# A change to a kernel

A Trainium2 kernel in raw Bass. Each change is traced through the code before it is run; then its result is given, and at the end why.

## The inputs

From the reference program:

~~~python
D_MODEL = 1024
BATCH = 1
SEQ = 256
DEPTH = 1
GRID_W = 64
CTX_LEN = 256
RMS_EPS = 1e-6
SHORT_CONV = 3
D_HYENA = 512
HYENA_ORDER = 2
HYENA_EMB_BANDS = 16
HYENA_EMB_DIM = 1 + 2 * HYENA_EMB_BANDS
HYENA_FILTER_HIDDEN = 64
HYENA_DECAY_TARGET = 1e-2
HYENA_MIN_DECAY = math.log(HYENA_DECAY_TARGET) / 1.5
HYENA_MAX_DECAY = math.log(HYENA_DECAY_TARGET) / 0.3
MLSTM_HEADS = 4
MLSTM_HEAD_DIM = 128
D_MLSTM = MLSTM_HEADS * MLSTM_HEAD_DIM
MLSTM_CHUNK = 128
N_BRANCHES = 2
HY_COLS = (HYENA_ORDER + 1) * D_HYENA
ML_COLS = 4 * D_MLSTM
GATE_COLS = 4 * MLSTM_HEADS
MERGE_COLS = N_BRANCHES * D_MODEL
ML_START = HY_COLS
GATE_START = ML_START + ML_COLS
MERGE_START = GATE_START + GATE_COLS
D_IN_PROJ = MERGE_START + MERGE_COLS
N_EXPERTS = 16
EC_CAPACITY_FACTOR = 2
D_FF_EXPERT = 2 * D_MODEL
DEPTH_2 = 2
HEAD_DIM = 64
ATTN_GROUPS = ((128, 1), (512, 4), (2048, 16))
N_GROUPS = len(ATTN_GROUPS)
HEADS_PER_GROUP = 6
N_ATTN_HEADS = N_GROUPS * HEADS_PER_GROUP
def setup_inputs(seed=0):
    out = dict(first_inputs(seed))
    for name, value in second_inputs(seed + 1).items():
        if name != "x":
            out[name + "_2"] = value
    return out
def setup_inputs(seed=0):
    import zlib
    import numpy as np
    out = dict(_drawn_inputs(seed))
    spreads = {}
    factors = {'b_ada': 3.164,
     'norm_mix_g': 8.0,
     'norm_ffn_g': 38.953,
     'hy_f_b1': 8.0,
     'hy_f_w2': 2.803,
     'hy_f_b2': 7.081,
     'hy_f_w3': 2.897,
     'ml_norm_g': 64.0,
     'rel_bias_2': 8.0,
     'b_in_2': 8.0,
     'ctx': 8.0,
     'c_ctx': 8.0,
     'b_in': 4.856,
     'ml_conv': 8.0,
     'w_branch_ml': 2.889,
     'final_norm_g': 2.704}
    for name, (base, spread) in spreads.items():
        noise = np.random.default_rng([zlib.crc32(name.encode()), seed]).standard_normal(out[name].shape)
        drawn = base * np.exp(spread * noise) if base else spread * noise
        out[name] = __import__('jax').numpy.asarray(drawn.astype(out[name].dtype))
    for name, factor in factors.items():
        out[name] = (out[name] * factor).astype(out[name].dtype)
    return out
~~~

## The kernel

This version passes the check below. Parts that the changes do not touch are left out, as marked.

~~~python
from contextlib import ExitStack
import numpy as np
import concourse.bass as bass
from concourse import mybir
F32 = mybir.dt.float32
F32R = mybir.dt.float32r
ACT = mybir.ActivationFunctionType
ALU = mybir.AluOpType
AX = mybir.AxisListType
P = 128
T = 256
D = 1024
# ... lines 13 to 25 left out
EXPERTS, CAP, FF = 16, 32, 2048
# ... lines 27 to 48 left out
    def add(self, name, n, engines="V"):
        self.first[name] = len(self.engine)
        for i in range(n):
            e = engines[i % len(engines)]
            self.per[e] += 1
            self.engine.append(e)
            self.count.append(self.per[e])
# ... lines 56 to 67 left out
def norm_units(units, name, turned, early):
# ... lines 69 to 71 left out
    units.add(f"{name}.last", 1, "V")
    units.freed_before(units.at(name, early), units.at(f"{name}.last"))
# ... lines 74 to 112 left out
def plan_units():
# ... lines 114 to 157 left out
    u.add("cols", 1)
# ... lines 159 to 169 left out
    u.add("bc5", 2, "A")
# ... lines 171 to 177 left out
        u.add(f"brl{c}", 1)
    u.add("yo1", 2)
    u.add("brl3", 1)
    for c in range(4):
        u.add(f"brh{c}", 1)
    u.add("shiftrow", 1)
    u.add("out1", 3)
    u.add("h2T.0", 2, "A")
    u.add("out1.last", 1)
# ... lines 187 to 192 stand in the diff
def kernel_program(nc, a, k, out):
    U = plan_units()
    with ExitStack() as ctx:
        def sb(name, cols, rows=P):
            return ctx.enter_context(nc.sbuf_tensor(name + "_sb", [rows, cols], F32))
        def sem(name):
            return ctx.enter_context(nc.semaphore(name))
        bank = [ctx.enter_context(nc.psum_tensor(f"bank{i}", [P, 512], F32)) for i in range(8)]
        arena_r = {}
        with ExitStack() as places:
            def part_tensor(name, cols):
                return places.enter_context(nc.sbuf_tensor(name + "_parts", [P, cols], F32R))
# ... lines 205 to 218 left out
        sm = sb("sm", 640)
# ... lines 220 to 222 left out
        def region(off, *dims):
            n = int(np.prod(dims))
            v = arena[:, off:off + n]
            if len(dims) == 2:
                return v.rearrange("p (a b) -> p a b", a=dims[0])
            if len(dims) == 3:
                return v.rearrange("p (a b c) -> p a b c", a=dims[0], b=dims[1])
            if len(dims) == 4:
                return v.rearrange("p (a b c d) -> p a b c d", a=dims[0], b=dims[1], c=dims[2])
            return v
# ... lines 233 to 235 left out
        x3 = x[:].rearrange("p (t d) -> p t d", t=2)
# ... lines 237 to 285 left out
        fnorm = region(16048, D)
        acc = region(21552, 2, D)
        sgs = region(23616, 2, P)
        sgT = region(23872, T)
        xg = region(24128, KD, CAP)
        sact = region(24616, 512)
        hact = region(25128, 512)
        hTs = region(25640, 4, P)
        ysb = region(26152, T)
        affn = region(26408, 2, 16)
        rank = region(26440, 2, 2)
# ... lines 297 to 302 stand in the diff
        qka = region(0, 18, T)
        va = region(4608, 2, AH * AD)
        relB = region(6912, AH, T)
        qkr = region(11520, 16, T)
        vr = region(15616, 2, 2048)
        sc = region(19712, 9, P)
        vbias_a = region(19712, AH * AD)
        rm = region(20864, 2, 2, T)
        pT = region(22016, 9, P)
# ... lines 312 to 382 left out
        names = """x_landed ctx_landed pack_b_landed pack_ac_landed tables_landed sin1_landed sin2_landed w3_landed
# ... lines 384 to 386 left out
            y_spec z_folded half_dft_landed merged_ready bc_diag dve_step act_step var_ready sqrt_ready unit_done freed_act
            freed_dve rel_saved rel_ready moe_landed xn2_ready x1_ready aff_ready rank_ready sel_ready
            row_masked row_spread gathered slots_used xg_copied xg_scaled sg_copied hact a_read hT_evac
            sgT_evac y_evac scat_done acc_done lay_landed vr_landed ln1_landed ln2_landed hi_ready
            lo_ready x_hi out_saved y_ready exp_done x_done yr_ready sc_ready
# ... lines 392 to 394 left out
        expert_landed = [sem(f"expert{i}_landed") for i in range(XRING)]
# ... lines 396 to 418 left out
        def in_slots(c0, *last):
            first = len(slots)
            for i, (unit, j) in enumerate(last):
# ... lines 422 to 454 left out
        PER_EXPERT = 12
        N_POST = N_PRE + PER_EXPERT * EXPERTS
# ... lines 457 to 479 left out
        for l in range(DEPTH_2):
# ... lines 481 to 501 left out
            for i in range(2):
                add_chunks(("mixo", l), a["w_out_2"][l], 512 * i, 512, U.at(f"mixo{l}", 1) if i == 0 else U.at(f"mixo{l}.last"))
# ... lines 504 to 508 left out
            for i in range(NF // 2):
                src = a["w_ffn_down_2"][l][2 * P * i:2 * P * (i + 1)].rearrange("(k p) c -> p k c", p=P)
                add_half(("down", l), src, U.at(f"down{l}.last"), i < NF // 2 - 1)
# ... lines 512 to 531 left out
        def wait_emptied(eng, name, n=None):
            last = {}
# ... lines 534 to 544 left out
        def _(sp):
# ... lines 546 to 560 left out
            for n, (parts, last) in enumerate(slots):
                if n >= RING:
# ... lines 563 to 567 left out
                    sp.wait_ge(s["unit_done"], slots[n - RING][1] + 1)
                load(n, parts)
                if n == S_ADA[0, 1]:
                    sp.dma_start(win.rearrange("p a b c -> p (a b c)"), k["win"]).then_inc(s["win_landed"], 16)
                    sp.dma_start(x3, a["x"][0].rearrange("(t p) d -> p t d", p=P)).then_inc(s["x_landed"], 16)
                if n == S_KC:
                    sp.dma_start(ctxn, a["ctx"][0].rearrange("(t p) d -> p t d", p=P)).then_inc(s["ctx_landed"], 16)
            sp.wait_ge(s["unit_done"], U.at("brh3") + 1)
# ... lines 576 to 579 left out
            sp.wait_ge(s["unit_done"], U.at("out1", 1) + 1)
            expert_load(0, 3)
            expert_load(0, 4)
            sp.wait_ge(s["unit_done"], U.at("out1.last") + 1)
            for c in range(5, XRING):
                expert_load(0, c)
            with sp.Fori(0, EXPERTS - 2, 2) as e:
                for c in range(XRING, XRING + 2 * PER_EXPERT):
                    sp.wait_ge(s["slots_used"], e * PER_EXPERT + (c - XRING + 1))
                    expert_load(e + c // PER_EXPERT, c % PER_EXPERT, c)
            for c in range(XRING, 2 * PER_EXPERT):
                sp.wait_ge(s["slots_used"], (EXPERTS - 2) * PER_EXPERT + c - XRING + 1)
                expert_load(EXPERTS - 2 + c // PER_EXPERT, c % PER_EXPERT, c)
            for n, (src, _, _, _) in enumerate(halves):
                if n < RING:
                    sp.wait_ge(s["slots_used"], EXPERTS * PER_EXPERT - XRING + EXPERT_RING[n] + 1)
                elif halves[n - RING][3]:
                    sp.wait_ge(s["slots_used"], EXPERTS * PER_EXPERT + halves[n - RING][3])
                else:
                    sp.wait_ge(s["unit_done"], halves[n - RING][2] + 1)
                sp.dma_start(half(n)[0], src).then_inc(half_landed[n % RING], 16)
                for l in range(DEPTH_2):
                    i = n - half_at["va", l] - RING
                    if n == (RING - 1 if l == 0 else half_at["ff", 0] + RING + 3):
                        if l == 0:
                            sp.wait_ge(s["slots_used"], EXPERTS * PER_EXPERT)
# ... lines 606 to 624 left out
            for i in range(4):
                t, h = divmod(i, 2)
                sp.wait_ge(s["y_ready"], i + 1)
                sp.dma_start(out[0, t * P:(t + 1) * P, 512 * h:512 * h + 512],
                             x3[:, t, 512 * h:512 * h + 512]).then_inc(s["out_saved"], 16)
# ... lines 630 to 632 left out
        def _(pool):
# ... lines 634 to 643 left out
            pool.wait_ge(s["unit_done"], U.at("filt6", 1) + 1)
# ... lines 645 to 648 left out
            def low_parts(m0, m1):
                for m in range(m0, m1):
# ... lines 651 to 653 left out
                    for q in range(4):
                        c = slice(512 * q, 512 * q + 512)
# ... lines 656 to 659 left out
            pool.wait_ge(s["unit_done"], U.at("num3.1") + 1)
            for dst, src in ((ltmask.rearrange("p t s -> p (t s)"), k["ltmask"]), (iota, k["iota"]),
                             (w_router, a["w_router"][0].rearrange("(p k) c -> p k c", p=P)),
                             (fnorm, spread_row(a["final_norm_g"], 0, D))):
# ... lines 664 to 670 left out
        def _(act):
            A = nc.scalar
            chain = [0]
            def link(ins):
                chain[0] += 1
                ins.then_inc(s["act_step"], 1)
                act.wait_ge(s["act_step"], chain[0])
            def take(name, i=0):
                u = U.at(name, i)
                assert U.engine[u] == "A", name
                act.wait_ge(s["unit_done"], u + 1)
                return bank[u % 8]
# ... lines 683 to 701 left out
            def ada_row(batch, i):
                b = take(f"ada{batch}.{i}")
                if batch:
                    act.wait_ge(s["unit_done"], U.at(f"adacol{batch - 1}", 3) + 1)
# ... lines 706 to 758 left out
            act.dma_start(rel_table, relbuf.unsqueeze(1).broadcast_to([AH, P, 384])).then_inc(s["rel_saved"], 16)
# ... lines 760 to 767 left out
            act.wait_ge(s["unit_done"], U.at("filtK", 7) + 1)
# ... lines 769 to 827 left out
            for h in range(HEADS):
# ... lines 829 to 832 left out
                for t in range(2):
                    b = take(f"inter{h}.{t}")
                    if h:
                        act.wait_ge(s["freed_dve"], U.count[U.at(f"num{h - 1}.{t}")])
# ... lines 837 to 841 left out
            def turned_rows(o):
                b = take(f"uT{o}", 0)
                if o:
                    act.wait_ge(s["unit_done"], U.at("uf0", 3) + 1)
# ... lines 846 to 849 left out
            for name, dst in (("bc2", bc2), ("bc5", bc5)):
# ... lines 851 to 861 left out
                high_part(S_OUT + i)
            act.wait_ge(s["unit_done"], U.at("brl3") + 1)
            for i in range(2):
                high_part(N_PRE + i)
            for t in range(2):
                for i in range(2):
                    give(A.copy(hT3[:, 4 * i:4 * i + 4, t * P:(t + 1) * P],
                                take(f"h2T.{t}", i)[:].rearrange("p (k t) -> p k t", k=4)))
            root(3, sm[:, 8:10], sm[:, 4:6])
# ... lines 871 to 884 stand in the diff
                    act.wait_ge(half_landed[n % RING], 16 * (n // RING + 1))
                    A.copy(half(n, ring_r)[1], half(n)[0]).then_inc(s["hi_ready"], 1)
                high_made[0] = max(high_made[0], count)
            root(4, sm[:, 8:10], sm[:, 4:6])
            nroot = [4]
            folds = [0]
            def take2(name, i=0):
                high_parts(halves_by(name, i) + AHEAD)
                return take(name, i)
            def set_aside(name, i, c=None):
                high_parts(halves_by(name, 2 * i + 1) + AHEAD)
                for j in range(2):
                    u, n = U.at(name, 2 * i + j), folds[0]
                    folds[0] += 1
                    act.wait_ge(s["unit_done"], u + 1)
                    if n >= 3:
                        act.wait_ge(s["folded"], n - 2)
                    A.activation(spare[:, n % 3], bank[u % 8][:, T:2 * T], ACT.Identity,
                                 bias=0.0 if c is None else colC[:, c + j:c + j + 1]).then_inc(s["spared"], 1)
            def take_folded(name, i=0, c=None):
# ... lines 905 to 908 left out
                return bank[u % 8]
# ... lines 910 to 912 left out
            def high_x(name, t):
                for i in range(2):
                    u = U.at(f"{name}.{t}", i)
                    act.wait_ge(s["unit_done"], u + 1)
                    A.copy(hTp[i][:, :, 0, t * P:(t + 1) * P],
                           bank[u % 8][:].rearrange("p (k t) -> p k t", k=4)).then_inc(s["x_hi"], 1)
# ... lines 919 to 929 left out
            for l in range(DEPTH_2):
# ... lines 931 to 955 left out
                for i in range(8):
                    b = take_folded(f"gr{l}.{i}", 0, l * P + E_GG + 2 * i)
                    if i >= 2:
                        act.wait_ge(s["freed_dve"], U.count[U.at(f"yrT{l}.{i - 2}")])
# ... lines 960 to 963 left out
                high_parts(halves_by(f"mixo{l}.last") + AHEAD)
# ... lines 965 to 968 left out
                for i in range(2, NF // 2):
                    b = take_folded(f"ffg{l}.{i}")
                    if i < 4:
                        act.wait_ge(s["freed_dve"], U.count[U.at(f"ffun{l}", i - 2)])
                    else:
                        act.wait_ge(s["freed_dve"], U.count[U.at(f"ffu{l}.{i - 2}")])
                    give(A.activation(gtmp[:, i % 2], b[:], ACT.Silu))
                    set_aside(f"ffu{l}.{i}", 0)
                high_parts(halves_by(f"down{l}.last") + AHEAD)
                norm_parts(f"xT{l + 1}" if l < DEPTH_2 - 1 else None)
        @block.vector
        def _(dve):
            V = nc.vector
            chain = [0]
            def link(ins):
                chain[0] += 1
                ins.then_inc(s["dve_step"], 1)
                dve.wait_ge(s["dve_step"], chain[0])
            def take(name, i=0):
                u = U.at(name, i)
                assert U.engine[u] == "V", name
                dve.wait_ge(s["unit_done"], u + 1)
                return bank[u % 8]
            def give(ins):
                ins.then_inc(s["freed_dve"], 1)
            def tt(o, i0, i1, op=ALU.mult):
                return V.tensor_tensor(o, i0, i1, op)
            def stt(o, i0, sc, i1, op0, op1):
                return V.scalar_tensor_tensor(o, i0, sc, i1, op0, op1)
# ... lines 998 to 1001 left out
            dve.wait_ge(s["freed_dve"], U.count[U.at("pack_b")])
            dve.sem_inc(s["cols_ready"], 1)
            def sine_arg(b, col, dst, tmp):
# ... lines 1005 to 1007 left out
                link(V.tensor_scalar(tmp, dst, 1 / (2 * np.pi), magic, ALU.mult, ALU.add))
                link(V.tensor_scalar(tmp, tmp, -magic, None, ALU.add))
                link(stt(dst, tmp, -c1, dst, ALU.mult, ALU.add))
                link(stt(dst, tmp, -c2, dst, ALU.mult, ALU.add))
# ... lines 1012 to 1015 left out
            dve.sem_inc(s["sin_arg1"], 1)
            dve.sem_inc(s["freed_dve"], 1)
# ... lines 1018 to 1024 left out
            dve.sem_inc(s["sin_arg2"], 1)
            dve.sem_inc(s["freed_dve"], 1)
            bn = sm[:, 64:64 + 48].rearrange("p (t h c) -> p t h c", t=4, h=2)
            def mean_square(src3, t0, n):
                for t in range(n):
                    for h in range(2):
                        ins = V.bn_stats(bn[:, t0 + t, h], src3[:, t, h * 512:(h + 1) * 512])
                    link(ins)
                    link(V.bn_aggr(sm[:, 16 + 2 * (t0 + t):18 + 2 * (t0 + t)], bn[:, t0 + t].rearrange("p h c -> p (h c)")))
# ... lines 1034 to 1038 left out
            def ada_row(batch, i):
                b = take(f"ada{batch}.{i}")
                if batch:
                    dve.wait_ge(s["unit_done"], U.at(f"adacol{batch - 1}", 3) + 1)
# ... lines 1043 to 1053 left out
            mean_square(x3, 0, 2)
            variance(0)
            dve.sem_inc(s["var_ready"], 1)
            filter_products("filt3", 3, 3)
            inv_root(1, sm[:, 4:6], sm[:, 8:10], sm[:, 12:14])
            for t in range(2):
                ins = V.tensor_scalar(xn[:, t], x3[:, t], sm[:, 12 + t:13 + t], None, ALU.mult)
# ... lines 1061 to 1065 left out
            dve.wait_ge(s["freed_dve"], U.count[U.at("reltab")])
            dve.sem_inc(s["rel_ready"], 1)
            ada_row(0, 3)
            def ada_columns(batch):
# ... lines 1070 to 1073 left out
                dve.wait_ge(s["freed_dve"], U.count[U.at(f"adacol{batch}", 3)])
                link(tt(adaT[:, c0:c0 + 16], adaT[:, c0:c0 + 16], colA[:, c0:c0 + 16].unsqueeze(2).broadcast_to([P, 16, 2]), ALU.add))
            def make_diag(chunk, dst, signal):
                for d in range(8):
                    ins = V.tensor_scalar(dst[:, d], ident[:], adaT[:, 8 * chunk + d, 0:1], None, ALU.mult)
                ins.then_inc(signal, 1)
            def gains(g0, j, r0, gc):
                link(stt(gcol[:, g0:g0 + 8], adaT[:, r0:r0 + 8, j], 1.0, colA[:, gc:gc + 8], ALU.add, ALU.mult))
# ... lines 1082 to 1084 left out
            dve.sem_inc(s["m_ready"], 1)
            def modulate(name, dst3, g0, src, sh0=0):
                for i in range(4):
                    if U.engine[U.at(name, i)] == "V":
                        b = take(name, i)
                        for j in range(2):
                            d = 2 * i + j
                            ins = V.tensor_scalar(dst3[:, d], b[:, j * T:(j + 1) * T], gcol[:, g0 + d:g0 + d + 1],
                                                  adaT[:, sh0 + d, src:src + 1], ALU.mult, ALU.add)
# ... lines 1094 to 1098 left out
            dve.sem_inc(s["ctx_var"], 1)
            dve.wait_ge(s["ctx_sqrt"], 1)
            link(V.reciprocal(sm[:, 14:16], sm[:, 10:12]))
            for t in range(2):
                ins = V.tensor_scalar(ctxn[:, t], ctxn[:, t], sm[:, 14 + t:15 + t], None, ALU.mult)
# ... lines 1104 to 1117 left out
            dve.sem_inc(s["filt_sum"], 1)
# ... lines 1119 to 1140 left out
            for i in range(1, 8, 2):
                b = take("filtK", i)
                o, f, q = i // 4, (i // 2) % 2, i % 2
                give(V.tensor_scalar(filtK[:, o, q, f], b[:], dftw[:, f:f + 1], None, ALU.mult))
# ... lines 1145 to 1147 left out
            dve.wait_ge(s["unit_done"], U.at("kc", 1) + 1)
# ... lines 1149 to 1159 left out
            link(tt(gl[:, 0:64].rearrange("p (s c) -> p s c", s=4), b[:, 0:64].rearrange("p (s c) -> p s c", s=4),
                    b_rows[:, 512:528].unsqueeze(1).broadcast_to([P, 4, 16]), ALU.add))
            for d in range(2):
                link(V.tensor_scalar(nlf[:, :, d], G4[:, :, 2 * d + 1], -1.0, 0.0, ALU.mult, ALU.max))
                link(stt(wk[:, :, d], G4[:, :, 2 * d + 1], -1.0, G4[:, :, 2 * d + 1], ALU.mult, ALU.max))
            dve.sem_inc(s["softplus_arg"], 1)
            dve.sem_inc(s["freed_dve"], 1)
            dve.wait_ge(s["softplus_l"], 1)
            link(tt(gl[:, 64:96], gl[:, 64:96], gl[:, 96:128], ALU.add))
            dve.sem_inc(s["lf_ready"], 1)
# ... lines 1170 to 1175 left out
            dve.wait_ge(s["freed_dve"], U.count[U.at("crow", 1)])
            link(V.tensor_reduce(rsm[:, 0:2], rw(1).rearrange("p (d t) -> p d t", d=2), AX.X, ALU.max))
            link(V.tensor_scalar(rsm[:, 0:2], rsm[:, 0:2], 0.0, None, ALU.max))
            link(V.tensor_scalar(rsm[:, 2:4], rsm[:, 0:2], -1.0, None, ALU.mult))
            link(tt(rsm[:, 4:5], rsm[:, 0:1], rw(0)[:, T - 1:T], ALU.subtract))
            link(tt(rsm[:, 5:6], rsm[:, 1:2], rw(0)[:, T:T + 1], ALU.subtract))
            dve.sem_inc(s["w_row_arg"], 1)
            give(V.tensor_copy(rw(2), take("xrow", 0)[0:4, :]))
            give(V.tensor_copy(rw(3), take("xrow", 1)[0:4, :]))
            dve.wait_ge(s["freed_dve"], U.count[U.at("xrow", 1)])
# ... lines 1186 to 1189 left out
            dve.sem_inc(s["inter_arg"], 1)
            link(V.tensor_scalar(tri, tri, -BIG, BIG, ALU.mult, ALU.add))
# ... lines 1192 to 1195 left out
            dve.sem_inc(s["freed_dve"], 1)
# ... lines 1197 to 1199 left out
            for i in range(2):
                b = take("kcn", i)
                for d in range(2):
                    w0 = 48 + (d * 2 + i) * 4
                    ins = tt(kw[:, d, i].rearrange("p (h c) -> p h c", h=4), b[:].rearrange("p (h c) -> p h c", h=4),
                             mcols[:, w0:w0 + 4].unsqueeze(2).broadcast_to([P, 4, P]))
# ... lines 1206 to 1208 left out
            dve.wait_ge(s["unit_done"], U.at("state", 3) + 1)
# ... lines 1210 to 1214 left out
            b = take("cols")
            link(V.tensor_copy(mcols[:, 0:48], b[:, 0:48]))
            link(V.tensor_scalar(mcols[:, 16:32], mcols[:, 16:32], float(DH) ** -0.5, None, ALU.mult))
            dve.sem_inc(s["cols_ready"], 1)
            dve.sem_inc(s["freed_dve"], 1)
            def w_distance(h):
                b = take(f"mb{h}")
                if h >= 2:
                    dve.wait_ge(s["unit_done"], U.at(f"num{h - 2}.1") + 1)
                elif h == 0:
                    dve.wait_ge(s["unit_done"], U.at("hc", 3) + 1)
                for d in range(2):
                    for i in range(2):
                        c = (d * 2 + i) * 4 + h
                        ins = stt(W[:, h % 2, 2 * d + i], b[:, d * T:(d + 1) * T], mcols[:, c:c + 1], tri[:, d, i],
# ... lines 1230 to 1233 left out
                dve.sem_inc(s["w_arg"], 1)
                dve.sem_inc(s["freed_dve"], 1)
            for h in range(HEADS):
# ... lines 1237 to 1239 left out
                for d in range(2):
                    wd = W[:, h % 2, 2 * d:2 * d + 2].rearrange("p i t -> p (i t)")
                    ins = stt(wd, b[:], float(DH) ** -0.5, wd, ALU.mult, ALU.mult)
# ... lines 1243 to 1253 left out
            def spectrum(o):
                b = take(f"uT{o}", 1)
                if o:
                    dve.wait_ge(s["unit_done"], U.at("uf0", 3) + 1)
                give(V.tensor_copy(unat[:, 1], b[:]))
                if o:
# ... lines 1260 to 1262 left out
                    dve.wait_ge(s["unit_done"], U.at("yo0", 1) + 1)
                for f in range(2):
# ... lines 1265 to 1272 left out
                    dve.wait_ge(s["freed_dve"], U.count[U.at(f"uf{o}", 2 * f + 1)])
                dve.sem_inc(s["y_spec"], 1)
            spectrum(0)
            dve.wait_ge(s["freed_dve"], U.count[U.at("num3.1")])
            den = NUM[:, :, :, :, 128:129].rearrange("p t h d c -> p (t h d) c")[:, :, 0]
            dn = sm[:, 24:40]
            link(stt(dn, den, -1.0, den, ALU.mult, ALU.max))
# ... lines 1280 to 1285 left out
            link(tt(nv[:, :, 0:128], nv[:, :, 0:128], dn.unsqueeze(2).broadcast_to([P, 16, P])))
# ... lines 1287 to 1290 left out
            link(V.tensor_scalar(sm[:, 32:40], sm[:, 32:40], 1.0 / DH, EPS, ALU.mult, ALU.add))
            dve.sem_inc(s["var_ready"], 1)
            inv_root(2, sm[:, 32:40], sm[:, 40:48], sm[:, 48:56])
            link(tt(hm, hm, sm[:, 48:56].unsqueeze(2).broadcast_to([P, 8, P])))
            dve.sem_inc(s["hm_ready"], 1)
            terms = Utmp[:, 2].rearrange("p (c s t) -> p c s t", c=2, s=2)
            for i in range(2):
                b = take("yo0", i)[:].rearrange("p (c s t) -> p c s t", c=2, s=2)
                c = slice(2 * i, 2 * i + 2)
# ... lines 1300 to 1305 left out
                dve.wait_ge(s["freed_dve"], U.count[U.at("yo0", i)])
            for i in range(2):
                b = take("hT", i)
                for j in range(2):
                    h = 2 * i + j
                    ins = stt(YB[:, h], b[:, j * T:(j + 1) * T], colB[:, D_MLG + h:D_MLG + h + 1], oT[:, h], ALU.mult, ALU.mult)
# ... lines 1312 to 1319 left out
            for i in range(2):
                b = take("yo1", i)[:].rearrange("p (c s t) -> p c s t", c=2, s=2)
                c = slice(2 * i, 2 * i + 2)
# ... lines 1323 to 1330 left out
                dve.wait_ge(s["freed_dve"], U.count[U.at("yo1", i)])
# ... lines 1332 to 1334 left out
            for c in range(4):
# ... lines 1336 to 1341 left out
                dve.wait_ge(s["freed_dve"], U.count[U.at(f"brh{c}")])
# ... lines 1343 to 1345 left out
            link(tt(wg_router, w_router, gcol[:, 16:24].unsqueeze(2).broadcast_to([P, KD, 16])))
            dve.sem_inc(s["router_scaled"], 1)
            give(V.tensor_copy(shift_row, take("shiftrow")[:, 0:16]))
            wait_emptied(dve, "bc2")
            for i in range(4):
                n, t = divmod(i, 2)
                u = U.at("out1", i) if i < 3 else U.at("out1.last")
                b = take("out1", i) if i < 3 else take("out1.last")
                dve.wait_ge(s["freed_dve"], U.count[u] - 1)
                link(tt(mtmp[:, 2], b[:], bc2[:, 512 * n:512 * n + 512]))
                v = x3[:, t, 512 * n:512 * n + 512]
                give(tt(v, v, mtmp[:, 2], ALU.add))
# ... lines 1358 to 1373 stand in the diff
            link(ins)
            dve.sem_inc(s["freed_dve"], 1)
            link(V.tensor_reduce(sm[:, 24:26], affn, AX.X, ALU.max))
            link(tt(affn, affn, sm[:, 24:26].unsqueeze(2).broadcast_to([P, 2, 16]), ALU.subtract))
            dve.sem_inc(s["soft_arg"], 1)
            dve.wait_ge(s["aff_exp"], 1)
            link(V.tensor_reduce(sm[:, 26:28], affn, AX.X, ALU.add))
            link(V.reciprocal(sm[:, 28:30], sm[:, 26:28]))
            link(tt(affn, affn, sm[:, 28:30].unsqueeze(2).broadcast_to([P, 2, 16])))
            dve.sem_inc(s["aff_ready"], 1)
            give(V.tensor_copy(affT, take("affT")[0:16, 0:T]))
            dve.wait_ge(s["freed_dve"], U.count[U.at("affT")])
            def select(e):
                tt(aff1, affT, ident[0:16, bass.ds(e, 1)].broadcast_to([16, T])).then_inc(s["row_masked"], 1)
                dve.wait_ge(s["row_spread"], e + 1)
                row = bank[3][:, T:2 * T]
                for t in range(2):
                    own = affn[:, t, bass.ds(e, 1)]
                    V.tensor_scalar(rjunk[0][:, t], row, own, 0.0, ALU.is_gt, ALU.add, accum_out=rank[:, 0, t:t + 1])
                    ins = V.scalar_tensor_tensor(rjunk[1][:, t], row, own, ltmask[:, t], ALU.is_equal, ALU.mult,
# ... lines 1394 to 1398 left out
                for t in range(2):
                    ins = V.tensor_scalar(sel[:, t], iota, rank[:, 0, t:t + 1], sm[:, 12 + t:13 + t], ALU.is_equal, ALU.mult)
                ins.then_inc(s["sel_ready"], 1)
            def gathered_tokens(e):
                dve.wait_ge(s["gathered"], e + 1)
                got = bank[1][:, 0:T].rearrange("p (d c) -> p d c", d=KD)
                tt(xg, got, gcol[:, 16:24].unsqueeze(2).broadcast_to([P, KD, CAP])).then_inc(s["xg_scaled"], 1)
                dve.wait_ge(s["xg_scaled"], e + 1)
                tt(xg, xg, adaT[:, 24:32, 0:1].broadcast_to([P, KD, CAP]), ALU.add).then_inc(s["xg_copied"], 1)
            def gated_selection(e):
                dve.wait_ge(s["sel_ready"], e + 1)
                for t in range(2):
                    ins = V.tensor_scalar(sgs[:, t].rearrange("p (g c) -> p g c", g=4),
                                          iota.unsqueeze(1).broadcast_to([P, 4, CAP]),
                                          rank[:, 0, t:t + 1], affn[:, t, bass.ds(e, 1)], ALU.is_equal, ALU.mult)
# ... lines 1414 to 1417 left out
            V.memset(acc, 0.0).then_inc(s["acc_done"], 1)
            def expert(e, last=False):
                if not last:
                    select(e + 1)
                dve.wait_ge(s["slots_used"], e * PER_EXPERT + 8)
                dve.wait_ge(s["a_read"], e + 1)
                tt(hact, bank[1][:], sact).then_inc(s["hact"], 1)
                dve.wait_ge(s["sg_turned"], e + 1)
                V.tensor_copy(sgT, bank[3][:, 0:T]).then_inc(s["sgT_evac"], 1)
                if not last:
                    gated_selection(e + 1)
                dve.wait_ge(s["hT_turned"], e + 1)
                V.tensor_copy(hTs.rearrange("p c t -> p (c t)"), bank[2][:]).then_inc(s["hT_evac"], 1)
                if not last:
                    gathered_tokens(e + 1)
                if last:
                    dve.wait_ge(s["acc_done"], EXPERTS)
                    wait_emptied(dve, "bc5")
# ... lines 1436 to 1441 stand in the diff
                    return
                for n in range(4):
                    o = acc[:, :, n * T:(n + 1) * T]
                    ins = tt(o, bank[4 + n][:].rearrange("p (t d) -> p t d", t=2), o, ALU.add)
                ins.then_inc(s["acc_done"], 1)
# ... lines 1447 to 1471 stand in the diff
                def summed(i):
                    c, t = order[i]
                    b = held[c, t] = take(name, i) if i < 3 else take(f"{name}.last")
                    link(stt(b[:], x3[:, t, 512 * c:512 * c + 512], ALPHA, b[:], ALU.mult, ALU.add))
                    return V.bn_stats(bn[:, t, c], b[:])
                def normed(t, ins):
                    nonlocal signalled
                    link(ins)
                    link(V.bn_aggr(sm[:, 24 + 2 * t:26 + 2 * t], bn[:, t].rearrange("p h c -> p (h c)")))
                    dve.sem_inc(s["var_ready"], 1)
# ... lines 1482 to 1484 left out
                    for c in range(2):
                        b = held[c, t][:]
                        ins = stt(b, b, sm[:, 24 + 2 * t:25 + 2 * t], w[:, 0, 512 * c:512 * c + 512], ALU.subtract, ALU.mult)
                    link(ins)
                    inv_root(nroot[0], sm[:, 25 + 2 * t:26 + 2 * t], sm[:, 8 + t:9 + t], sm[:, 16 + t:17 + t])
                    for c in range(2):
                        ins = stt(x3[:, t, 512 * c:512 * c + 512], held[c, t][:], sm[:, 16 + t:17 + t],
                                  w[:, 1, 512 * c:512 * c + 512], ALU.mult, ALU.add)
# ... lines 1493 to 1495 left out
                        dve.sem_inc(s["freed_dve"], 1)
# ... lines 1497 to 1519 left out
            def fold(name, i, outs=None):
                b = bank[U.at(name, 2 * i) % 8]
                for j in range(2):
                    n, v = folds[0], bank[U.at(name, 2 * i + j) % 8]
# ... lines 1524 to 1529 left out
            def fold_first(name, i):
                b = fold(name, i)
                dve.sem_inc(s["freed_dve"], 1)
                return b
            for l in range(DEPTH_2):
# ... lines 1535 to 1543 left out
                for i in range(9):
                    fold(f"qka{l}", i, qka[:, 2 * i:2 * i + 2])
                    dve.sem_inc(s["freed_dve"], 2)
                def attention_out(j):
                    b = take(f"attn{l}.{j}")
                    for t in range(2):
                        ins = V.tensor_scalar(ya[:, t, j * AD:(j + 1) * AD], b[:, t * AD:(t + 1) * AD], sm[:, 62 + t:63 + t], None, ALU.mult)
                    give(ins)
                relg = relB.rearrange("p (g j) t -> p g j t", g=NG)
                for j in range(HPG):
                    b0, b1, b2 = (take(f"score{l}.{j}", i) for i in range(3))
                    if j:
                        dve.wait_ge(s["unit_done"], U.at(f"pT{l}.{j - 1}", 2) + 1)
                    else:
                        dve.wait_ge(s["freed_dve"], U.count[U.at(f"va{l}", 5)])
# ... lines 1559 to 1561 left out
                    give(stt(sc[:, 0:3], b0[:, 0:384].rearrange("p (g t) -> p g t", g=3), scale, relg[:, :, j, P:T], ALU.mult, ALU.add))
                    give(stt(c1[:, 0:2], b1[:].rearrange("p (g t) -> p g t", g=2), scale, relg[:, 0:2, j], ALU.mult, ALU.add))
                    give(stt(c1[:, 2], b2[:, 0:T], scale, relg[:, 2, j], ALU.mult, ALU.add))
                    dve.wait_ge(s["freed_dve"], U.count[U.at(f"score{l}.{j}", 2)])
                    V.tensor_reduce(sm[:, 56:57], sc[:, 0:3], AX.XY, ALU.max)
                    link(V.tensor_reduce(sm[:, 57:58], sc[:, 3:9], AX.XY, ALU.max))
                    link(V.tensor_scalar(sm[:, 58:60], sm[:, 56:58], -1.0, None, ALU.mult))
                    dve.sem_inc(s["sc_ready"], 1)
# ... lines 1570 to 1573 left out
                    if QKR_AT[j]:
                        for i in range(QKR_AT[j]):
                            hh = sum(QKR_AT[:j]) + i
                            b2 = fold_first(f"qkr{l}.{j}", i)[:].rearrange("p (q t) -> p q t", q=2)
                            cos2 = rope[:, 0].unsqueeze(1).broadcast_to([P, 2, T])
                            sin2 = rope[:, 1].unsqueeze(1).broadcast_to([P, 2, T])
# ... lines 1580 to 1589 left out
                    if j:
                        dve.wait_ge(s["freed_dve"], U.count[U.at(f"attn{l}.{j - 1}")])
# ... lines 1592 to 1598 left out
                for h in range(RH):
                    b = take(f"rs{l}.{h}")
                    if h >= 2:
                        dve.wait_ge(s["unit_done"], U.at(f"ro{l}.{h - 2}", 1) + 1)
                    give(tt(pr[:, h % 2], b[:, 0:384], decay[:, h]))
                for h in range(RH):
                    for t in range(2):
                        dve.wait_ge(s["freed_act"], U.count[U.at(f"ro{l}.{h}", t)])
                        c = 2 * (2 * h + t)
                        link(V.bn_stats(bn[:, 0, 0], yr[:, t, h * 512:(h + 1) * 512]))
                        link(V.bn_aggr(sm[:, 24 + c:26 + c], bn[:, 0, 0]))
                mvr = sm[:, 24:40].rearrange("p (n c) -> p n c", c=2)
                link(V.tensor_scalar(sm[:, 0:8], mvr[:, :, 1], LN_EPS, None, ALU.add))
                dve.sem_inc(s["var_ready"], 1)
                nroot[0] += 1
                root8 = nroot[0]
                for n in range(8):
                    fold(f"gate{l}", n)
                    dve.sem_inc(s["freed_dve"], 1)
# ... lines 1618 to 1621 left out
                    link(V.tensor_scalar(v, v, sm[:, 24 + 2 * n:25 + 2 * n], sm[:, 16 + n:17 + n], ALU.subtract, ALU.mult))
                    if t == 1:
                        dve.sem_inc(s["yr_ready"], 1)
                for c in range(8):
                    fold(f"gr{l}.{c}", 0)
                    dve.sem_inc(s["freed_dve"], 1)
# ... lines 1628 to 1646 left out
                if l == 0:
                    dve.wait_ge(s["x_done"], 4)
                layer_norm(f"mixo{l}", ((0, 0), (0, 1), (1, 0), (1, 1)), ln1, s["ln1_landed"], 32 * (l + 1),
                           s["x_done"], 8 * l + 4, f"x2T{l}", 8 * l + 4)
# ... lines 1651 to 1654 left out
                for i in range(2, NF // 2):
                    fold(f"ffg{l}.{i}", 0)
                    dve.sem_inc(s["freed_dve"], 1)
# ... lines 1658 to 1665 left out
                layer_norm(f"down{l}", ((0, 0), (1, 0), (0, 1), (1, 1)), ln2, s["ln2_landed"], 32 * (l + 1),
                           s["x_done"] if inner else s["y_ready"], 8 * (l + 1) if inner else 0,
                           f"xT{l + 1}" if inner else None, 8 * (l + 1))
        @block.tensor
        def _(pe):
            M = nc.tensor
            def open_unit(name, i=0):
# ... lines 1673 to 1676 left out
                return bank[u % 8]
            def close(ins):
                ins.then_inc(s["unit_done"], 1)
            def mm(o, l, r, first=True, last=True):
                return M.matmul(o, l, r, start=first, stop=last)
            def tr(o, i):
                return M.transpose(o, i, ident[:])
            def gemm_T(name, i, w, cols, xT, nk=KD):
                b = open_unit(name, i)
                for j, c in enumerate(cols):
# ... lines 1687 to 1887 left out
            b = open_unit("cols")
# ... lines 1889 to 1948 left out
            for i, (name, dg) in enumerate((("bc2", diag), ("bc5", diag5))):
# ... lines 1950 to 1970 left out
            def turn_out(t):
                wait_emptied(pe, "out1" if t == 0 else "out1.last", 3 if t == 0 else 1)
                for i in range(2):
                    b = open_unit(f"h2T.{t}", i)
                    for j in range(4):
                        ins = tr(b[:, j * P:(j + 1) * P], x3[:, t, 4 * i + j:D:8])
# ... lines 1977 to 1985 left out
            for q in range(KD):
                ins = mm(b[:, 0:16], adaT[:, 24 + q, 0:1].broadcast_to([P, P]), w_router[:, q], q == 0, q == KD - 1)
            close(ins)
            for n in range(2):
                for t in range(2):
                    if n + t == 2:
                        split_N("out1.last", 0, S_OUT + 2, merged_pair, 1, between=lambda: turn_out(0))
# ... lines 1993 to 2005 left out
            def spread_gates(e):
                pe.wait_ge(s["row_masked"], e + 1)
                mm(bank[3][:, T:2 * T], ones[0:16], aff1).then_inc(s["row_spread"], 1)
            def gather(e):
                pe.wait_ge(s["sel_ready"], e + 1)
                for d in range(KD):
                    for t in range(2):
                        ins = mm(bank[1][:, d * CAP:(d + 1) * CAP], x3[:, t, d:D:8], sel[:, t], t == 0, t == 1)
# ... lines 2014 to 2016 left out
            def expert(e, pair, second, last=False):
                def slot_of(c, n):
                    place = PER_EXPERT * second + c
                    pe.wait_ge(expert_landed[place % XRING], 16 * (place // XRING + 1) + pair * (16 * PER_EXPERT // XRING))
                    return expert_slot(place, n)
                pe.wait_ge(s["xg_copied"], e + 1)
                for c in range(8):
                    w = slot_of(c, 2)
                    o = bank[c // 4]
                    for q in range(2):
                        kt_ = 2 * (c % 4) + q
                        for g in range(4):
                            ins = mm(o[32 * g:32 * g + 32, :], xg[:, kt_], w[:, q, 512 * g:512 * g + 512], kt_ == 0, kt_ == 7)
                    ins.then_inc(s["slots_used"], 1)
                    if c == 3 and not last:
                        spread_gates(e + 1)
                pe.wait_ge(s["sg_copied"], e + 1)
                if not last:
                    pe.wait_ge(s["sel_ready"], e + 2)
                for t in range(2):
                    ins = tr(bank[3][:, t * P:(t + 1) * P], sgs[:, t])
                ins.then_inc(s["sg_turned"], 1)
                pe.wait_ge(s["hact"], e + 1)
                for c in range(4):
                    ins = tr(bank[2][:, c * P:(c + 1) * P], hact[:, c:512:4])
                ins.then_inc(s["hT_turned"], 1)
                if not last:
                    gather(e + 1)
                pe.wait_ge(s["hT_evac"], e + 1)
                for r in range(4):
                    w = slot_of(8 + r, 4)
                    for c in range(4):
                        for g in range(4):
                            ins = mm(bank[0][32 * g:32 * g + 32, 0:T], hTs[:, c, 32 * r:32 * r + 32], w[:, c, T * g:T * (g + 1)],
                                     r + c == 0, r + c == 6)
                    ins.then_inc(s["slots_used"], 1)
                pe.wait_ge(s["y_evac"], e + 1)
                pe.wait_ge(s["sgT_evac"], e + 1)
                pe.wait_ge(s["acc_done"], e + 1)
# ... lines 2056 to 2068 stand in the diff
                return high, low
            def mm3(o, lhs, rhs, first, last):
                mm(o, lhs[0], rhs[0], first, False)
                mm(o, lhs[0], rhs[1], False, False)
                return mm(o, lhs[1], rhs[0], False, last)
            def both(pair, *at):
                return tuple(v[at] for v in pair)
            def tokens(q, t):
                v = hTp[q // 4][:, q % 4, :, t * P:(t + 1) * P]
                return v[:, 0], v[:, 1]
# ... lines 2079 to 2091 left out
            def cols_T(o, n, c, xT, nk):
                w = weights(n)
                for q in range(nk):
                    ins = mm3(o, both(w, slice(None), q, slice(c, c + P)), both(xT, slice(None), q), q == 0, q == nk - 1)
# ... lines 2096 to 2101 left out
            def turn_x(name, t, count):
                for i in range(2):
                    pe.wait_ge(s["x_done"], count + 2 * t + i + 1)
                    b = open_unit(f"{name}.{t}", i)
                    for j in range(4):
                        d = 4 * i + j
                        ins = tr(b[:, j * P:(j + 1) * P], x3[:, t, d * P:(d + 1) * P])
                    close(ins)
            def first_chunk_N(name, n, turned, count):
                for t in range(2):
                    b = open_unit(name, t)
                    for q in range(KD):
# ... lines 2114 to 2118 left out
                        ins = mm3(b[:], tokens(q, t), both(w, slice(None), q % 4), q == 0, q == KD - 1)
                        if t == 1 and q == 3:
                            ins.then_inc(s["slots_used"], 1)
                    close(ins)
            def chunk_N(name, i0, n, width, xT, made=None):
# ... lines 2124 to 2126 left out
                for h in range(steps):
# ... lines 2128 to 2130 left out
                    for t in range(2):
                        for q in range(nk):
                            kt_ = h * nk + q
                            x_ = tokens(kt_, t) if xT is hTp else both(xT, slice(None), kt_, slice(t * P, (t + 1) * P))
                            ins = mm3(banks[t][:, 0:width], x_,
                                      both(w, slice(None), q, slice(0, width)), kt_ == 0, kt_ == KD - 1)
                        if h == steps - 1:
                            close(ins)
                    if h < steps - 1:
                        ins.then_inc(s["slots_used"], 1)
# ... lines 2141 to 2146 stand in the diff
                for i in range(9):
                    unit_wide(f"qka{l}", i, half_at["qka", l] + i)
                wait_emptied(pe, f"qka{l}")
                def attention(j):
                    wait_emptied(pe, f"pT{l}.{j}")
                    if j == 0:
                        wait_emptied(pe, f"va{l}")
                    b = open_unit(f"attn{l}.{j}")
                    for t in range(2):
# ... lines 2156 to 2235 left out
                for t in range(2):
                    b = open_unit(f"mixo{l}", 2) if t == 0 else open_unit(f"mixo{l}.last")
                    for q in range(KD):
# ... lines 2239 to 2242 left out
                        ins = mm3(b[:], both(mergedp, slice(None), q, slice(t * P, (t + 1) * P)), both(w, slice(None), q % 4),
                                  q == 0, q == KD - 1)
                        if t == 1 and q == 3:
                            ins.then_inc(s["slots_used"], 1)
# ... lines 2247 to 2260 left out
                banks = [open_unit(f"down{l}", i) for i in range(3)] + [open_unit(f"down{l}.last")]
                def down_product(i, t, c):
                    w = weights(half_at["down", l] + i)
                    for q in range(2):
                        kt_ = 2 * i + q
                        ins = mm3(banks[2 * t + c][:], both(hFp, slice(None), kt_, slice(t * P, (t + 1) * P)),
                                  both(w, slice(None), q, slice(512 * c, 512 * c + 512)), kt_ == 0, kt_ == NF - 1)
                    if i == NF // 2 - 1:
                        close(ins)
                    elif (t, c) == (1, 1):
                        ins.then_inc(s["slots_used"], 1)
# ... lines 2272 to 2300 left out
    tt = np.linspace(0.0, 1.0, T, dtype=f)[:, None]
# ... lines 2302 to 2380 left out
~~~

## The check

Each version is built for the chip and then run in the instruction-level simulator with its race detector on. The run must end, and the outputs must be finite and agree with the reference within bounds. A version can fail by a data race, a semaphore race, a deadlock, NaN or inf, wrong values, a read of memory that it has not written, or a refusal by the build. The simulator fills memory that was never written with NaN and refuses most reads of bytes that still belong to an earlier tile.

## Change 1, to the kernel above

~~~diff
--- before.py
+++ after.py
@@ -187,6 +187,7 @@
     u.add("h2T.1", 2, "A")
     u.add("route", 1)
     u.add("affT", 1)
+    u.add("result", 2)
     for l in range(DEPTH_2):
         layer_units(u, l)
     return u
@@ -297,6 +298,7 @@
         affT = arena[0:16, 26504:26760]
         diag5 = region(17424, 8, P)
         bc5 = region(28712, D)
+        gate_rows = region(5376, T)
         wg_router = region(17072, KD, 16)
         shift_row = region(17200, 16)
         rjunk = region(4096, 2, T), region(4608, 2, T)
@@ -871,14 +873,16 @@
             A.activation(cst[:, 3:4], cst[:, 1:2], ACT.Exp)
             act.wait_ge(s["soft_arg"], 1)
             A.activation(affn.rearrange("p t e -> p (t e)"), affn.rearrange("p t e -> p (t e)"), ACT.Exp).then_inc(s["aff_exp"], 1)
-            def expert(e):
+            def expert(e, last=False):
                 act.wait_ge(s["slots_used"], e * PER_EXPERT + 4)
                 A.activation(sact, bank[0][:], ACT.Silu).then_inc(s["a_read"], 1)
+                if last:
+                    return
                 act.wait_ge(s["slots_used"], e * PER_EXPERT + 12)
                 A.copy(ysb, bank[0][:, 0:T]).then_inc(s["y_evac"], 1)
             with act.Fori(0, EXPERTS - 1) as e:
                 expert(e)
-            expert(EXPERTS - 1)
+            expert(EXPERTS - 1, True)
             high_made = [0]
             def high_parts(count):
                 for n in range(high_made[0], min(count, len(halves))):
@@ -1358,16 +1362,16 @@
                 dve.wait_ge(s["freed_dve"], U.count[u])
                 ins = V.bn_stats(bn[:, t, n], v)
             link(ins)
-            def rms(kroot):
+            def rms(kroot, stats):
                 for t in range(2):
-                    link(V.bn_aggr(sm[:, 16 + 2 * t:18 + 2 * t], bn[:, t].rearrange("p h c -> p (h c)")))
+                    link(V.bn_aggr(sm[:, 16 + 2 * t:18 + 2 * t], stats[:, t].rearrange("p h c -> p (h c)")))
                 m2 = sm[:, 16:20].rearrange("p (t c) -> p t c", c=2)
                 link(tt(sm[:, 4:6], m2[:, :, 0], m2[:, :, 0]))
                 link(tt(sm[:, 4:6], sm[:, 4:6], m2[:, :, 1], ALU.add))
                 link(V.tensor_scalar(sm[:, 4:6], sm[:, 4:6], EPS, None, ALU.add))
                 dve.sem_inc(s["var_ready"], 1)
                 inv_root(kroot, sm[:, 4:6], sm[:, 8:10], sm[:, 12:14])
-            rms(3)
+            rms(3, bn)
             b = take("route")
             for t in range(2):
                 ins = stt(affn[:, t], b[:, t * 16:(t + 1) * 16], sm[:, 12 + t:13 + t], shift_row, ALU.mult, ALU.add)
@@ -1436,6 +1440,12 @@
                     for t in range(2):
                         link(tt(acc[:, t], acc[:, t], bc5))
                         link(tt(x3[:, t], x3[:, t], acc[:, t], ALU.add))
+                    for g in range(4):
+                        rows_ = slice(32 * g, 32 * g + 32)
+                        ins = V.tensor_copy(gate_rows[rows_], bc5[rows_, g * T:(g + 1) * T])
+                    link(ins)
+                    dve.wait_ge(s["slots_used"], EXPERTS * PER_EXPERT)
+                    tt(ysb, bank[0][:, 0:T], gate_rows).then_inc(s["y_evac"], 1)
                 dve.wait_ge(s["scat_done"], e + 1)
                 dve.wait_ge(s["acc_done"], e + 1)
                 if last:
@@ -1447,25 +1457,25 @@
             with dve.Fori(0, EXPERTS - 1) as e:
                 expert(e)
             expert(EXPERTS - 1, True)
+            result = [bank[4 + n][:].rearrange("p (t d) -> p t d", t=2) for n in range(4)]
+            quarter = [slice(n * T, (n + 1) * T) for n in range(4)]
+            quarter_bn = sm[:, 64:64 + 48].rearrange("p (t h c) -> p t h c", t=2, h=4)
             for n in range(4):
-                cols = slice(n * T, (n + 1) * T)
-                ins = tt(acc[:, :, cols], bank[4 + n][:].rearrange("p (t d) -> p t d", t=2),
-                         bc5[:, cols].unsqueeze(1).broadcast_to([P, 2, T]))
-            ins.then_inc(s["acc_done"], 1)
-            dve.wait_ge(s["acc_done"], EXPERTS + 1)
-            for h in range(2):
-                cols = slice(h * 512, h * 512 + 512)
-                for t in range(2):
-                    ins = tt(x3[:, t, cols], x3[:, t, cols], acc[:, t, cols], ALU.add)
-                link(ins)
-                for t in range(2):
-                    ins = V.bn_stats(bn[:, t, h], x3[:, t, cols])
+                ins = tt(result[n], result[n], x3[:, :, quarter[n]], ALU.add)
             link(ins)
-            rms(4)
             for t in range(2):
-                for h in range(2):
-                    v = x3[:, t, 512 * h:512 * h + 512]
-                    stt(v, v, sm[:, 12 + t:13 + t], fnorm[:, 512 * h:512 * h + 512], ALU.mult, ALU.mult).then_inc(s["x_done"], 1)
+                for n in range(4):
+                    ins = V.bn_stats(quarter_bn[:, t, n], result[n][:, t])
+            link(ins)
+            rms(4, quarter_bn)
+            for t in range(2):
+                for n in range(4):
+                    ins = stt(x3[:, t, quarter[n]], result[n][:, t], sm[:, 12 + t:13 + t], fnorm[:, quarter[n]], ALU.mult, ALU.mult)
+                    if n % 2:
+                        ins.then_inc(s["x_done"], 1)
+            dve.wait_ge(s["x_done"], 4)
+            dve.sem_inc(s["acc_done"], 1)
+            dve.sem_inc(s["freed_dve"], 2)
             nroot, folds = [4], [0]
             def layer_norm(name, order, w, landed_sem, landed_count, signal, signalled, turned=None, n0=0):
                 held = {}
@@ -2056,13 +2066,14 @@
                 for t in range(2):
                     for g in range(4):
                         ins = mm(bank[4 + g][:, t * T:(t + 1) * T], sgT[32 * g:32 * g + 32, t * P:(t + 1) * P], ysb[32 * g:32 * g + 32])
+                        if last and (t, g) in ((0, 3), (1, 2)):
+                            ins.then_inc(s["unit_done"], 1)
                 ins.then_inc(s["scat_done"], 1)
             with pe.Fori(0, EXPERTS - 2, 2) as e:
                 expert(e, e, 0)
                 expert(e + 1, e, 1)
             expert(EXPERTS - 2, EXPERTS - 2, 0)
             expert(EXPERTS - 1, EXPERTS - 2, 1, True)
-            pe.wait_ge(s["acc_done"], EXPERTS + 1)
             def weights(n):
                 pe.wait_ge(s["lo_ready"], n + 1)
                 low, high = half(n, ring_r)
@@ -2141,6 +2152,7 @@
             for l in range(DEPTH_2):
                 if l == 0:
                     turn_x(f"xT{l}", 0, 0)
+                    pe.wait_ge(s["acc_done"], EXPERTS + 1)
                 first_chunk_N(f"va{l}", half_at["va", l], f"xT{l}", 8 * l)
                 for i in range(1, 3):
                     chunk_N(f"va{l}", 2 * i, half_at["va", l] + 2 * i, 512 if i < 2 else 128, hTp)
~~~

### Trace

1. Hunks in order.
 - `plan_units` gains `result` (2 units, engine V) between `affT` and the layer units, so every layer unit's bank `u % 8` moves by 2.
 - `gate_rows = region(5376, T)` names arena columns 5376 to 5631.
 - ACT's last expert returns after its `Silu`; its `ysb` copy and its `y_evac` increment go.
 - `rms` takes the statistics view as an argument.
 - DVE's last expert builds `gate_rows` from `bc5`, waits `slots_used`, writes `ysb` and increments `y_evac`.
 - The DVE tail adds `x3` into banks 4 to 7 in place, takes statistics there, writes `x3`, then raises `acc_done` by 1 and `freed_dve` by 2.
 - PE's last scatter raises `unit_done` twice.
 - PE's wait for `acc_done` 17 moves behind `turn_x("xT0", 0, 0)`.

2. Gate algebra. Expert output row group g of `bank[0]` holds model columns `g*T:(g+1)*T`, because the scatter sends `ysb[32*g:32*g+32]` to `bank[4 + g]`. `gate_rows[rows_] = bc5[rows_, g*T:(g+1)*T]` uses the same mapping. The earlier experts' sum is gated by `tt(acc, acc, bc5)` and added to `x3` there. Experts 0 to 14 are gated once, in `acc`, and expert 15 once, in `ysb`; the new sum `result[n] + x3` is the old value.

3. Does `y_evac` still reach 16? ACT's `Fori(0, 15)` gives 15 and DVE gives 1. PE's last wait is `e + 1` = 16. DVE waits `slots_used` 192, which PE reaches after its fourth down-product group; that needs only `hT_evac` 16, incremented by DVE earlier in the same call. `acc_done` is then 1 + 15 = 16, from the memset and experts 0 to 14. There is no cycle.

4. Can the two sources of `y_evac` be confused? PE passes the wait for 15 only after ACT's fifteenth increment, and only later issues the products that bring `slots_used` to 192. DVE's increment follows that. The order is forced.

5. `ysb` reuse: expert 14's scatter reads it, and DVE's expert 14 ended with `dve.wait_ge(s["scat_done"], e + 1)`, so the overwrite is behind that read. `bank[0]` is finished at 192, and PE then waits for `y_evac` before going on. `tt(ysb, bank[0][:, 0:T], gate_rows)` has one PSUM input, which the Trainium skill permits for VectorE. The four copies run on matching 32-partition starts, and `link(ins)` covers the last of an ordered queue before the multiply reads them.

6. Are the bytes of `gate_rows` shared? The printed neighbours are `rjunk` (4096 to 5119) and, in the layers, `va` (4608 to 6911). `va` is produced from `va0` products, which come after PE's `acc_done` 17, hence after the multiply. Other MoE regions such as `aff1` and `ltmask` are declared in left-out lines; no printed region of the MoE phase overlaps.

7. ACT leaves the loop without waiting for 192. Would it then overwrite expert slots through `high_parts`? The first call executed after the loop is `root(4, ...)`; `high_parts` is only defined before it. `root(4)` pairs with the `var_ready` that `rms(4, quarter_bn)` raises, after `scat_done` 16. The lost wait is thus covered by a later one, assuming `root` waits as its pairing with `inv_root` implies.

8. In-place PSUM work: `tt(result[n], result[n], x3[...])` is fp32 with one PSUM operand and one from SBUF. DVE reaches it after `scat_done` 16, which sits on PE's final matmul; matmuls complete in order. `link(ins)` separates the adds from `bn_stats`, and another separates these from `bn_aggr`. `quarter_bn` is 2 × 4 × 6 = 48 columns, exactly `sm[:, 64:112]`; four equal counts of 256 aggregate to the right mean and variance.

9. Unit counts: the increments at (0,3) and (1,2) bring `unit_done` past both `result` units. Neither is the instruction that carries `scat_done`. No printed consumer takes `result`; DVE uses `scat_done`. `freed_dve` +2 matches the two V units and comes after the wait for `x_done` 4, so later counts agree.

10. The moved PE wait is the sharp place. `turn_x` i = 0 waits `x_done` 1: DVE has then written quarters 0 and 1 of t = 0, which are exactly `x3` columns 0 to 511, read by d = 0 to 3. i = 1 waits 2 and reads columns 512 to 1023. The SBUF side is ordered.

11. But which banks does `xT0.0` write? DVE at `x_done` 1 still reads banks 6 and 7 for t = 0, and at `x_done` 2 still reads 4 to 7 for t = 1. A transpose into any of these would collide. The index is u % 8, and lines 114 to 157 of the plan are left out, so the residue cannot be formed. `open_unit` would not obviously guard it: if `xT0.0` heads the layer units, the units 8 before it are `h2T.0` and `out1.last`, freed long ago. Inserting two units that no code opens changes the banks of `xT0.0`; only a residue placing them in 0 to 3 makes the early turn safe. The printed lines show no conflict.

12. Banks 0 to 3 at that time: bank 0 was read before `y_evac`, banks 1 to 3 before `hact`, `hT_evac` and `sgT_evac`. They are idle. `first_chunk_N` comes after `acc_done` 17, which DVE raises behind `x_done` 4, so from there all banks 4 to 7 are quiet. The later `open_unit` waits on `result` are met by the `freed_dve` increments issued at the same point.

13. Weighing: counts, waits and algebra close. The riskiest new access is `xT0.0`'s transpose beside DVE's reads of banks 4 to 7; its safety rests on the two-unit shift, whose residue is unprinted. Behind it, `pe.wait_ge(s["acc_done"], EXPERTS + 1)` closes everything else. The forecast is a pass, with a PSUM race as the main alternative.

Verdict before the run: it passes the check (chance of passing: 76 in 100).

### Result

The version passed the check. It also gave the right result on a Trainium2 chip.

## Why change 1 passed

A near version deadlocked:

~~~text
DeadlockException: Deadlock detected!
simulate(): machine quiescent with 29 timeline(s) still parked — deadlock:
  core 0 I-1658: parked on SemWait { wait: SyncWait { sync_type: semaphore, id: 157, ant_name: Some("unit_done"), wait_mode: sem_ge_imm, wait_value: Some(161), wait_reg: None }, receive_overhead_ns: 8 }
  core 0 I-3970: parked on SemWait { wait: SyncWait { sync_type: semaphore, id: 157, ant_name: Some("unit_done"), wait_mode: sem_ge_imm, wait_value: Some(161), wait_reg: None }, receive_overhead_ns: 11 }
[cut]
~~~

From that version to this one:

~~~diff
--- before.py
+++ after.py
@@ -2067,4 +2067,6 @@
                     for g in range(4):
                         ins = mm(bank[4 + g][:, t * T:(t + 1) * T], sgT[32 * g:32 * g + 32, t * P:(t + 1) * P], ysb[32 * g:32 * g + 32])
+                        if last and (t, g) in ((0, 3), (1, 2)):
+                            ins.then_inc(s["unit_done"], 1)
                 ins.then_inc(s["scat_done"], 1)
             with pe.Fori(0, EXPERTS - 2, 2) as e:
~~~

The plan counts units with one semaphore, `unit_done`, and `take` waits for `U.at(...) + 1`. `u.add("result", 2)` raises every layer unit's number by two, yet no printed code opens or closes `result`. The line that pays for it is `if last and (t, g) in ((0, 3), (1, 2)):` with `ins.then_inc(s["unit_done"], 1)`. On the drain side, `dve.sem_inc(s["freed_dve"], 2)` matches the two V units.

The near version lacks only those two increments. Its message shows two instructions parked on `unit_done` at 161, for unit 160. That is likely the first of `xT0.0`: PE closes both units of `xT0.0`, four transposes each, the count stops two short of plan at 160, and PE goes no further.

If so, `result` is units 158 and 159, banks 6 and 7, and `xT0.0` gets 160 and 161, banks 0 and 1. That is what makes the early `turn_x` safe: DVE still reads banks 4 to 7 then, and without the two units the transposes would land on 6 and 7 (not run). The rule of counting comes from the code and the message; that the same bank must not be touched by two engines at once comes from the Trainium skill's PSUM page.

The trace in hindsight. The forecast was right. Step 9 decided it: two planned units, two `unit_done` increments, two `freed_dve` increments. It stopped at the agreement and did not say that later waits would hang without them, which the near run shows.

Step 3 is false in "needs only `hT_evac` 16": `slot_of(8 + r, 4)` also waits on `expert_landed`; the absence of a cycle stands. Step 5 is loose in "ended with": a wait for `acc_done` and four adds into `acc` follow that `scat_done` wait in the same call; the order it claims stands.

Step 11 rested on left-out lines and left the bank residue open. The pass settles that doubt in the simulator, and the near message likely gives the number, 160 % 8 = 0, so banks 0 and 1. Step 7 leaned on the unprinted body of `root`, and step 6 on unprinted regions; the pass shows no fault in either.

To carry over. When units are added to a plan whose position fixes both a running semaphore count and a PSUM bank, check that each added unit is signalled and freed exactly once, and recompute the banks of the units behind it against whatever is still being read.
